# A change to a kernel

A Trainium2 kernel in Tile. Each change is traced through the code before it is run; then its result is given, and at the end why.

## The inputs

From the reference program:

~~~python
D_MODEL = 2048
BATCH = 1
SEQ = 256
DEPTH = 1
DEC_BATCH = 8
DEC_SEQ = 8
PAST_LEN = 1024
PAGE_SIZE = 128
D_CONV = D_MODEL // 2
CONV_WIDTH = 3
HEAD_DIM = 64
N_HEADS = (D_MODEL // 2) // HEAD_DIM
N_KV_HEADS = N_HEADS // 4
GROUP = N_HEADS // N_KV_HEADS
D_ATTN = N_HEADS * HEAD_DIM
D_KV = N_KV_HEADS * HEAD_DIM
WINDOW = 128
NUM_BUCKETS = 32
MAX_DISTANCE = 128
D_FF = -(-8 * D_MODEL // (3 * 256)) * 256
EPS = 1e-6
SPLIT_SIZES = (D_CONV, D_CONV, D_CONV, D_ATTN, D_KV, D_KV, D_MODEL, D_MODEL)
D_IN_PROJ = 3 * D_CONV + D_ATTN + 2 * D_KV + 2 * D_MODEL
kernel_name = 'hybrid_shortconv_swa_sink_decoder_step'
_drawn_inputs = setup_inputs
def setup_inputs(seed: int = 0) -> dict:
    key = jax.random.key(seed)
    ks = jax.random.split(key, 20)
    f32 = jnp.float32
    wc = min(WINDOW, PAST_LEN)
    def nrm(k, shape, scale):
        return jax.random.normal(k, shape, f32) * scale
    return {
        'x_prompt': nrm(ks[0], (BATCH, SEQ, D_MODEL), 1.0),
        'x_sample': nrm(ks[1], (DEC_BATCH, DEC_SEQ, D_MODEL), 1.0),
        'cache_k': nrm(ks[2], (DEPTH, DEC_BATCH, wc, N_KV_HEADS, HEAD_DIM), 1.0),
        'cache_v': nrm(ks[3], (DEPTH, DEC_BATCH, wc, N_KV_HEADS, HEAD_DIM), 1.0),
        'state_conv': nrm(ks[4], (DEPTH, DEC_BATCH, CONV_WIDTH - 1, D_CONV), 1.0),
        'rel_bias': nrm(ks[5], (NUM_BUCKETS, N_HEADS), 0.5),
        'w_in': nrm(ks[6], (DEPTH, D_MODEL, D_IN_PROJ), D_MODEL ** -0.5),
        'w_conv': nrm(ks[7], (DEPTH, CONV_WIDTH, D_CONV), CONV_WIDTH ** -0.5),
        'w_conv_out': nrm(ks[8], (DEPTH, D_CONV, D_MODEL), D_CONV ** -0.5),
        'sinks': nrm(ks[9], (DEPTH, N_HEADS), 0.5),
        'w_attn_out': nrm(ks[10], (DEPTH, D_ATTN, D_MODEL), D_ATTN ** -0.5),
        'w_o': nrm(ks[11], (DEPTH, D_MODEL, D_MODEL), D_MODEL ** -0.5),
        'g_mix': 1.0 + nrm(ks[12], (DEPTH, D_MODEL), 0.02),
        'g_ffn': 1.0 + nrm(ks[13], (DEPTH, D_MODEL), 0.02),
        'w_gate': nrm(ks[14], (DEPTH, D_MODEL, D_FF), D_MODEL ** -0.5),
        'w_up': nrm(ks[15], (DEPTH, D_MODEL, D_FF), D_MODEL ** -0.5),
        'w_down': nrm(ks[16], (DEPTH, D_FF, D_MODEL), D_FF ** -0.5),
        'g_final': 1.0 + nrm(ks[17], (D_MODEL,), 0.02),
    }
def setup_inputs(seed=0):
    import zlib
    import numpy as np
    out = dict(_drawn_inputs(seed))
    spreads = {}
    factors = {'sinks': 8.0, 'g_ffn': 4.149, 'g_final': 2.825}
    for name, (base, spread) in spreads.items():
        noise = np.random.default_rng([zlib.crc32(name.encode()), seed]).standard_normal(out[name].shape)
        drawn = base * np.exp(spread * noise) if base else spread * noise
        out[name] = __import__('jax').numpy.asarray(drawn.astype(out[name].dtype))
    for name, factor in factors.items():
        out[name] = (out[name] * factor).astype(out[name].dtype)
    return out
~~~

## The kernel

This version passes the check below. Parts that the changes do not touch are left out, as marked.

~~~python
import math
from contextlib import ExitStack
import concourse.bass as bass
import concourse.tile as tile
from concourse import mybir
from concourse._compat import with_exitstack
F32 = mybir.dt.float32
F32R = mybir.dt.float32r
AF = mybir.ActivationFunctionType
ALU = mybir.AluOpType
AX = mybir.AxisListType
PSUM = bass.MemoryType.PSUM
D = 2048
TP, NB, TS = 256, 8, 8
T = TP + NB * TS
DC = 1024
NH, NKV, HD, GRP = 16, 4, 64, 4
DKV = NKV * HD
WIN = 128
NBK = 32
FF = 5632
EPS = 1e-6
NEG = -1.0e30
P = 128
KC = D // P
CW = 256
KT = 4
O_B, O_C, O_H, O_Q = 0, DC, 2 * DC, 3 * DC
O_GC = O_Q + NH * HD
O_GA = O_GC + D
EL = 384
VX = 16 + KC * T
LAG = 3
VW = 16
E0 = D - 512
TR = T - P
NS = 5
JS = T // NS
NP = 8
JT = T // NP
JR = P // NP
JM = 2 * JT - JR
XB = [1] * 4 + [2] * 6
LEAD_X, LEAD_C, LEAD_A, LEAD_M, LEAD_F, LEAD_L = 16, 8, 8, 24, 40, 48
TOK = [(0, 128), (128, 128), (256, 64)]
@with_exitstack
def hybrid_layer(ctx: ExitStack, tc: tile.TileContext, a: dict, o: list):
# ... lines 48 to 52 left out
    cst = ctx.enter_context(tc.tile_pool(name="cst", bufs=1))
    wp = ctx.enter_context(tc.tile_pool(name="wp", bufs=3))
    wk = ctx.enter_context(tc.tile_pool(name="wk", bufs=2))
    acc = ctx.enter_context(tc.tile_pool(name="acc", bufs=4, space=PSUM))
    aux_p = ExitStack()
    aux = [aux_p.enter_context(tc.tile_pool(name="aux", bufs=4, space=PSUM))]
    dr = ctx.enter_context(tc.tile_pool(name="dr", bufs=1, space=bass.MemoryType.DRAM))
    def ps_acc(name):
        return acc.tile([P, 512], F32, tag="acc", name=name)
    def ps_aux(name):
        return aux[0].tile([P, 512], F32, tag="aux", name=name)
    uid = [0]
    def u(s):
        uid[0] += 1
        return f"{s}_{uid[0]}"
    def after(*marks):
        es = ExitStack()
        for m in marks:
            es.enter_context(tc.issue_after(m.ins))
        return es
    UL = TP + 2 + NB * (TS + 2)
    def tmp(tag, name):
        return wk.tile([P, UL], F32, tag=tag, name=u(name))
    def raw_tile():
        return wp.tile([P, KT, CW], F32, tag="wraw", name=u("wraw"), bufs=4)
    def placed(ap):
        return ap.rearrange("p (s j) -> p s j", s=NP)
    def turns(ap):
        return ap.rearrange("p s (i b) -> p i s b", b=4)
    def fives(ap):
        return ap.rearrange("p (s j) -> p s j", s=NS)
    def rows_in(flat, lead, step, at):
        def row(k):
            return fives(flat[:, lead:lead + NS * step])[:, :, at(k):at(k) + JS]
        return row
    def row_tiles(pool, names, n, lead, tags=None):
        step = n * JS + 16
        size = -(-(lead + NS * step) // JS) * JS
        tiles = [pool.tile([P, size], F32R, tag=t, name=n_) for n_, t in zip(names, tags or names)]
        return [rows_in(t, lead, step, lambda k: k * JS) for t in tiles]
    def part_tiles():
        hi = wp.tile([P, KT, CW], F32R, tag="whi", name=u("whi"), bufs=3)
        lo = wp.tile([P, KT, CW], F32R, tag="wlo", name=u("wlo"), bufs=3)
        return hi, lo
    def split_to(hi, lo, src):
        last["hi"] = nc.scalar.activation(hi, src, AF.Copy)
        last["lo"] = nc.vector.tensor_sub(lo, src, hi.bitcast(F32))
    def load_cols(w, k0, n, c0, behind=()):
        raw = raw_tile()
        mark["load"] = nc.sync.dma_start(raw[:, :n, :], w[c0 // CW, :, k0:k0 + n, :])
        hi, lo = part_tiles()
        with after(*behind):
            split_to(hi[:, :n, :], lo[:, :n, :], raw[:, :n, :])
        return hi, lo
    mark = {}
    side_work = [None]
    pending = []
    last = {}
    def tick():
        if side_work[0] is not None:
            with after(*last.values()):
                next(side_work[0], None)
    def passes(order, end):
        seq, low = [], []
        for k, c in order:
            if end and low and low[-1][1] != c:
                seq, low = seq + low, []
            seq += [(k, c, 0), (k, c, 1)]
            low.append((k, c, 2))
            if len(low) > LAG:
                seq.append(low.pop(0))
        return seq + low
    def product(load, nk, xh, xl, name, tiles=None, loaded=None):
        ps = [ps_acc(u(name)) for _ in range(2)]
        k0 = 0
        for n in tiles or [min(KT, nk - k) for k in range(0, nk, KT)]:
            hi, lo = load(k0, n)
            if loaded:
                loaded()
            order = [(k, c) for k in range(n) for c in range(2)]
            if k0 + n == nk:
                order.sort(key=lambda kc: kc[1])
            for k, c, i in passes(order, k0 + n == nk):
                kc = k0 + k
                w, x = ((hi, xh), (hi, xl), (lo, xh))[i]
                last["mm"] = nc.tensor.matmul(
                    turns(fives(ps[c][:, :T])), w[:, k, c * P:(c + 1) * P], turns(x(kc)),
                    start=(kc == 0 and i == 0), stop=(kc == nk - 1 and i == 2),
                )
            k0 += n
            while pending:
                with after(last["lo"], last["mm"]):
                    pending.pop(0)()
            tick()
        return ps
    def two_parts(src, tags=("ta", "tb")):
        n = src.shape[-1]
        hi, lo = (wk.tile([P, UL], F32R, tag=t, name=u("part"))[:, :n] for t in tags)
        nc.scalar.activation(hi, src, AF.Copy)
        nc.vector.tensor_sub(lo, src, hi.bitcast(F32))
        return hi, lo
    def over_partitions(out, parts):
        for i, x in enumerate(parts):
            nc.tensor.matmul(out, ones_r, x, start=i == 0, stop=i == 1)
    def flip(ap):
        *rest, (step, n) = ap.ap
        return bass.AP(ap.tensor, ap.offset + (n - 1) * step, [*rest, (-step, n)])
    ident = cst.tile([P, P], F32, name="ident")
    ones = cst.tile([P, 1], F32, name="ones")
    ones_r = cst.tile([P, P], F32R, name="ones_r")
    nc.vector.memset(ones, 1.0)
    nc.vector.tensor_copy(ones_r, ones.to_broadcast([P, P]))
    st_sb = cst.tile([P, 8, 2 * NB], F32, name="st_sb")
    sink_bc = cst.tile([P, NH], F32, name="sink_bc")
    nsink = cst.tile([P, NH], F32, name="nsink")
    sink_s = cst.tile([P, 1], F32, name="sink_s")
    bias_s = cst.tile([P, WIN + TS], F32, name="bias_s")
    blk = cst.tile([64, NB], F32, name="blk")
    rb = cst.tile([P, T], F32, name="rb")
    rbsq = cst.tile([P, T], F32, name="rbsq")
    rbq = cst.tile([P, T], F32, name="rbq")
    def rstd_of(ss, shape, name, pool, out=None):
        v = pool.tile(shape, F32, tag=f"rs_v{shape[1]}", name=u(name))
        nc.vector.tensor_scalar(v, ss, 1.0 / D, EPS, op0=ALU.mult, op1=ALU.add)
        return inv_root(v, shape, name, pool, out)
    def inv_root(v, shape, name, pool, out=None):
        s = pool.tile(shape, F32, tag=f"rs_s{shape[1]}", name=u(name))
        r = pool.tile(shape, F32, tag=f"rs_r{shape[1]}", name=u(name))
        last["root"] = nc.scalar.activation(s, v, AF.Sqrt)
        nc.vector.reciprocal(r, s)
        nc.vector.scalar_tensor_tensor(s, r, -0.5, r, op0=ALU.mult, op1=ALU.mult)
        nc.vector.tensor_mul(s, s, v)
        out = r if out is None else out
        last["inv"] = nc.vector.scalar_tensor_tensor(out, s, 1.5, r, op0=ALU.add, op1=ALU.mult)
        return out
    def sum_root(ss, shape, name, pool):
        v, s, r = (pool.tile(shape, F32, name=name + x) for x in "vsr")
        nc.scalar.activation(s, ss, AF.Sqrt, bias=eps, scale=1.0 / D)
        nc.scalar.activation(v, ss, AF.Identity, bias=eps, scale=1.0 / D)
        nc.vector.reciprocal(r, s)
        nc.vector.scalar_tensor_tensor(s, r, -0.5, r, op0=ALU.mult, op1=ALU.mult)
        nc.vector.tensor_mul(s, s, v)
        nc.vector.scalar_tensor_tensor(r, s, 1.5, r, op0=ALU.add, op1=ALU.mult)
        return r
    xp = ctx.enter_context(tc.tile_pool(name="xp", bufs=1))
    xh, xl = row_tiles(xp, ("xh_t", "xl_t"), KC, LEAD_X, ("xh", "xl"))
    xv = xp.tile([P, VX + 56], F32, name="xv")
    g_mix, g_ffn, wcv, g_fin = xv[:, 0:VW], xv[:, VX:VX + 16], xv[:, VX + 16:VX + 40], xv[:, VX + 40:]
    hT = xv[:, VW:VX].rearrange("p (k t) -> p k t", k=KC)
    e_scr = dr.tile([NH, EL], F32, name="e_scr")
    def in_pair(c0, name, **kw):
        return product(lambda k0, n: load_cols(w_in, k0, n, c0), KC, xh, xl, name, **kw)
    zp = ExitStack()
    zz = zp.enter_context(tc.tile_pool(name="zz", bufs=1, side="right"))
    qs = zz.tile([P, 2, NB, GRP * TS], F32, name="qs")
    kT = zz.tile([P, 2, T], F32, name="kT")
    vT = zz.tile([P, 2, T], F32, name="vT")
    vn = [zz.tile([P, DKV], F32, name=f"vn{t}") for t in range(3)]
    xacc = zz.tile([P, T], F32, name="xacc")
    rel = zz.tile([NBK, NH], F32, name="rel")
    oh = zz.tile([NBK, WIN], F32, name="oh")
    rel_r = zz.tile([NBK, 2, NH], F32R, name="rel_r")
    oh_r = zz.tile([NBK, WIN], F32R, name="oh_r")
    sp = ExitStack()
    st = sp.enter_context(tc.tile_pool(name="st", bufs=1))
    def x_load(i, eng=nc.sync):
        c0, c1 = (VW + sum(XB[:j]) * T if 0 < j < len(XB) else j and VX + 56 for j in (i, i + 1))
        return eng.dma_start(xv[:, c0:c1], a["x_v"][:, c0:c1])
    x_load(0)
    first_w = wp.tile([P, KT // 2, 2 * DKV], F32, tag="wraw", name="first_w", bufs=4)
    nc.scalar.dma_start(first_w[:, 0, 0:CW], w_kv[0, :, 0, 0:CW])
    nc.sync.dma_start(first_w[:, 0, CW:], w_kv[0, :, 0, CW:])
    behind = x_load(1, nc.scalar)
    first_root = st.tile([P, 1], F32, name="first_root")
    nc.gpsimd.memset(ident, 0.0)
    nc.gpsimd.affine_select(
        out=ident, in_=ident, compare_op=ALU.not_equal, fill=1.0, base=0, pattern=[[-1, P]],
        channel_multiplier=1,
    )
    wm = ps_aux("wm")
    one = lambda n: nc.const_aps.tensor(1.0, [P, n], mybir.dt.bfloat16)
    for n in [CW] * 15 + [P] * 7:
        nc.tensor.matmul(wm[:, :n], one(P), one(n), start=True, stop=True)
    def x_prep(kc):
        if kc == 0:
            m1 = nc.vector.tensor_scalar(xh(kc), fives(hT[:, kc, :]), g_mix[:, kc:kc + 1], None, op0=ALU.mult)
        else:
            m1 = nc.scalar.activation(xh(kc), fives(hT[:, kc, :]), AF.Copy, scale=g_mix[:, kc:kc + 1])
        m2 = nc.vector.scalar_tensor_tensor(
            xl(kc), fives(hT[:, kc, :]), g_mix[:, kc:kc + 1], xh(kc).bitcast(F32),
            op0=ALU.mult, op1=ALU.subtract,
        )
        mark[kc] = (m1, m2)
    CK = 2 * DKV
    def load_kv(k0, n):
        raw = first_w if k0 == 0 else wp.tile([P, KT // 2, CK], F32, tag="wraw", name=u("wraw"), bufs=4)
        if k0 == 0:
            with after(behind):
                nc.scalar.activation(first_root, ones, AF.Sqrt)
        else:
            nc.sync.dma_start(raw[:, :n, :], w_kv[0, :, k0:k0 + n, :])
        hi = wp.tile([P, KT // 2, CK], F32R, tag="whi", name=u("whi"), bufs=3)
        lo = wp.tile([P, KT // 2, CK], F32R, tag="wlo", name=u("wlo"), bufs=3)
        with after(*mark[k0]):
            if k0 == 0:
                for c0, c1 in ((0, P), (P, CW), (CW, CK)):
                    last["hi"] = nc.scalar.activation(hi[:, 0, c0:c1], raw[:, 0, c0:c1], AF.Copy)
                last["lo"] = nc.vector.tensor_sub(lo[:, 0, :], raw[:, 0, :], hi[:, 0, :].bitcast(F32))
            elif k0 == 4:
                for k in range(n):
                    split_to(hi[:, k, :], lo[:, k, :], raw[:, k, :])
            else:
                split_to(hi[:, :n, :], lo[:, :n, :], raw[:, :n, :])
        return hi, lo
    def kv_product(tiles, x_after):
        ps = [ps_acc(u("kv")) for _ in range(4)]
        k0 = 0
        x_prep(0)
        for i, n in enumerate(tiles):
            hi, lo = load_kv(k0, n)
            if i == 0:
                x_prep(1)
            for b in x_after.get(i, ()):
                x_load(b)
            order = [(k, c) for k in range(n) for c in range(4)]
            if k0 + n == KC:
                order.sort(key=lambda kc: kc[1])
            seq = passes(order, k0 + n == KC)
            if i == 0:
                seq.sort(key=lambda kcm: kcm[2])
            for k, c, m in seq:
                kc = k0 + k
                if k0 and (k, c, m) == (0, 3 if n > 1 else 1, 0) and k0 + n < KC:
                    for kk in range(tiles[i + 1]):
                        x_prep(k0 + n + kk)
                    tick()
                w, x = ((hi, xh), (hi, xl), (lo, xh))[m]
                last["mm"] = nc.tensor.matmul(
                    turns(fives(ps[c][:, :T])), w[:, k, c * P:(c + 1) * P], turns(x(kc)),
                    start=(kc == 0 and m == 0), stop=(kc == KC - 1 and m == 2),
                )
            k0 += n
            if i == 0:
                tick()
        return ps
    sk = a["sinks"]
    gate = st.tile([P, 1], F32, name="gate")
    def small_loads():
        behind = nc.gpsimd.tensor_copy(gate, xh(7)[:, 0, 0:1].bitcast(F32))
        with after(behind):
            nc.gpsimd.dma_start(rel, a["rel_bias"])
            nc.gpsimd.dma_start(oh, a["c_onehot"])
            nc.gpsimd.dma_start(sink_bc, sk[0].partition_broadcast(P))
            nc.gpsimd.dma_start(sink_s, bass.AP(sk.tensor, sk.offset, [[1, NH], [0, TS], [1, 1]]))
            nc.gpsimd.dma_start(st_sb, a["state_t"])
            nc.gpsimd.dma_start(blk, a["c_block"])
    def squares(*chunks):
        for k in chunks:
            t = tmp("t" + "abcd"[k % 4], "sq")[:, :T] if k else xacc
            nc.scalar.activation(t, hT[:, k, :], AF.Square)
            if k:
                nc.vector.tensor_add(xacc, xacc, t)
    def start_rest():
        yield
        squares(0)
        yield
        squares(1)
        yield
        squares(2)
        yield
        squares(3)
        for k in range(4, 12, 2):
            yield
            if k == 6:
# ... lines 327 to 339 left out
        def tile(shape, dtype, tag, name):
            return tmp({"v": "tb", "s": "tc", "r": "td"}[tag[3]], name)[:, :shape[1]]
    def first_norm():
        squares(12, 13, 14, 15)
        nc.vector.tensor_scalar(nsink, sink_bc, -1.0, None, op0=ALU.mult)
        e_sb = pr.tile([P, 2, 2 * WIN], F32, tag="w", name="e_sb", bufs=1).rearrange("p g k -> p (g k)")[:NH, :EL]
# ... lines 346 to 369 left out
    yy = yp.enter_context(tc.tile_pool(name="yy", bufs=1))
    cv_h, cv_l = row_tiles(yy, ("cv_h", "cv_l"), 8, LEAD_C)
    at_row = 2 * NS * JS + JS
    at_t = yy.tile([P, LEAD_A + 8 * at_row + 16], F32R, name="at_t")
    def at_rows(part):
        return [rows_in(at_t, LEAD_A + ch * at_row, 2 * JS + 16, lambda _: part * JS)(0) for ch in range(8)]
    at_h, at_l = (rows.__getitem__ for rows in (at_rows(0), at_rows(1)))
    g18 = yy.tile([P, 8, 2 + 2 * NB], F32, name="g18")
    pr_p = ExitStack()
    pr = pr_p.enter_context(tc.tile_pool(name="pr", bufs=1, side="right"))
    k2 = pr.tile([P, NKV, 2, TP], F32R, name="k2")
    k2h, k2l = k2[:, :, 0], k2[:, :, 1]
    sides = pr.tile([P, 2, WIN], F32, name="sides")
# ... lines 383 to 388 left out
    def q2(ch, par):
        o = LEAD_A + ch * at_row + par * TP
        return at_t[:, o:o + TP]
    def kv_natural(t):
# ... lines 393 to 400 left out
        if t > 0:
            kn = pr.tile([P, 4, WIN], F32, tag="s", name=u("kn"), bufs=3).rearrange("p g k -> p (g k)")[:, :DKV]
# ... lines 403 to 411 left out
    def cache_shift():
        for b in range(0, NB, 2):
            for dst, src in ((nk_s, a["cache_k"]), (nv_s, a["cache_v"])):
                with after(mark["load"]):
                    nc.sync.dma_start(
                        dst[0, b:b + 2, 0:WIN - TS].rearrange("b t h d -> t b (h d)"),
                        src[0, b:b + 2, TS:WIN].rearrange("b t h d -> t b (h d)"),
                    )
                yield
    def bias_load(kv, gp):
        bias = pr.tile([P, 2, 2 * WIN], F32, tag="bias", name=u("bias"), bufs=2)
        nc.gpsimd.dma_start(
            bias,
            bass.AP(
                e_scr.tensor, e_scr.offset + (kv * GRP + gp * 2) * EL, [[1, P], [EL, 2], [1, 2 * WIN]]
            ),
        )
        return bias
    def prompt_scores(kv, gp, bias):
        j, par = kv // 2, kv % 2
        s = pr.tile([P, 4, WIN], F32, tag="s", name=u("s"), bufs=3)
# ... lines 433 to 443 left out
        w = pr.tile([P, 2, 2 * WIN], F32, tag="w", name=u("w"), bufs=1)
        nc.vector.tensor_add(w, ps1.rearrange("p (g k) -> p g k", g=2), flip(bias))
        nc.vector.tensor_max(s[:, 2:4], w[:, :, 0:WIN], w[:, :, WIN:2 * WIN])
        p0 = ps0.rearrange("p (g two k) -> p g two k", g=2, two=2)
        nc.vector.tensor_add(s[:, 0:2], p0[:, :, 0], flip(bias[:, :, 0:WIN]))
        nc.vector.tensor_add(s[:, 0:2], p0[:, :, 1], s[:, 0:2])
        return s
    def prompt_softmax(kv, gp, s):
        h0 = kv * GRP + gp * 2
        mx = wk.tile([P, 2, 2], F32, tag="mx", name=u("mx"))
        den = wk.tile([P, 2, 2], F32, tag="den", name=u("den"))
        es = wk.tile([P, 2, 2], F32, tag="es", name=u("es"))
# ... lines 456 to 461 left out
        for n in range(4):
            b, g = n // 2, n % 2
            nc.scalar.activation(
                s[:, n], s[:, n], AF.Exp, bias=mx[:, b, g:g + 1], accum_out=den[:, b, g:g + 1]
            )
        nc.scalar.activation(es, es, AF.Exp)
        return den, es
    def prompt_norm(s, den, es):
        nc.vector.tensor_add(den, den, es)
        nc.vector.reciprocal(den, den)
        for n in range(4):
            nc.vector.tensor_scalar(s[:, n], s[:, n], den[:, n // 2, n % 2:n % 2 + 1], None, op0=ALU.mult)
    def prompt_pt(s):
        pt = pr.tile([P, 3, 2 * WIN], F32, tag="pT", name=u("pT"), bufs=4)
# ... lines 476 to 500 left out
    def two_to(dh, dl, src):
        nc.scalar.activation(dh, src, AF.Copy)
        nc.vector.tensor_sub(dl, src, dh.bitcast(F32))
    def prompt_attention():
        units = [(j * 2 + par, gp) for j in range(2) for gp in range(2) for par in range(2)]
        bias, sc, sm, pts = {}, {}, {}, {}
        bias[0] = bias_load(*units[0])
        for i in range(len(units) + 3):
            if i < len(units):
                if i + 1 < len(units):
                    bias[i + 1] = bias_load(*units[i + 1])
                sc[i] = prompt_scores(*units[i], bias.pop(i))
                yield
                sm[i] = prompt_softmax(*units[i], sc[i])
# ... lines 515 to 526 left out
    def sample_attention(sm):
        kf = sm.tile([P, NB, 2, W2], F32, name="kf")
        for h in range(0, NB, 2):
            nc.gpsimd.dma_start(kf[:, h:h + 2, :, 0:WIN], a["cache_kt"][:, h:h + 2])
        s = sm.tile([P, NB, W2], F32, name="s_s")
# ... lines 532 to 555 left out
        def vals(b):
            cv = sm.tile([P, DKV], F32, tag="ckv", name=u("cv"), bufs=8)
            nc.gpsimd.dma_start(cv, a["cache_v"][0, b].rearrange("t h d -> t (h d)"))
            return cv
        cvs = {b: vals(b) for b in range(NB)}
        mx = wk.tile([P, NB], F32, tag="smx", name="smx")
        den = wk.tile([P, NB], F32, tag="sden", name="sden")
        es = wk.tile([P, NB], F32, tag="ses", name="ses")
# ... lines 564 to 567 left out
        for b in range(NB):
            nc.scalar.activation(
                s[:, b, :], s[:, b, :], AF.Exp, bias=mx[:, b:b + 1], accum_out=den[:, b:b + 1]
            )
        nc.scalar.activation(es, es, AF.Exp)
        yield
        nc.vector.tensor_add(den, den, es)
        nc.vector.reciprocal(den, den)
        for b in range(NB):
            nc.vector.tensor_scalar(s[:, b, :], s[:, b, :], den[:, b:b + 1], None, op0=ALU.mult)
        pn = sm.tile([P, NB, TS], F32, name="pnew")
        nc.vector.tensor_copy(pn, s[:, :, WIN:W2])
        yield
        ptw = sm.tile([P, NB * P], F32, name="ptw")
# ... lines 582 to 588 left out
        pns = sm.tile([64, P], F32, name="pns")
        nc.vector.tensor_copy(pns, pp[:64, 0:P])
        ptn = sm.tile([64, NB, P], F32, name="ptn")
# ... lines 592 to 623 left out
    def keys_twice():
        for kv in range(NKV):
            j, r0 = kv // 2, kv % 2 * 64
            src = kT[r0:r0 + 64, j, 0:TP]
            for o0 in (r0, 64 - r0):
                nc.scalar.activation(k2h[o0:o0 + 64, kv, :], src, AF.Copy)
            for o0 in (r0, 64 - r0):
                nc.vector.tensor_sub(k2l[o0:o0 + 64, kv, :], src, k2h[r0:r0 + 64, kv, :].bitcast(F32))
            yield
    def kv_work():
        yield from first_norm()
        for t in range(3):
            kv_natural(t)
        yield
        yield from keys_twice()
    def attention():
        yield from prompt_attention()
        pr_p.close()
        with tc.tile_pool(name="sm", bufs=1, side="right") as sm:
            yield from sample_attention(sm)
# ... lines 644 to 663 left out
    for cp in range(4):
# ... lines 665 to 672 left out
        for c in range(2):
# ... lines 674 to 686 left out
            n = UL - 2
            nc.scalar.activation(cv[:, :n], ue[:, 0:n], AF.Copy, scale=wcv[:, ch:ch + 1])
            for jj in (1, 2):
                nc.vector.scalar_tensor_tensor(
# ... lines 691 to 713 left out
    mm = mp_.enter_context(tc.tile_pool(name="mm", bufs=1, side="right"))
    m_h, m_l = row_tiles(mm, ("m_h", "m_l"), KC, LEAD_M)
    def conv_state():
        nc.gpsimd.dma_start(ncv, g18)
        yield
        yield from cache_shift()
# ... lines 720 to 745 left out
    hp = ctx.enter_context(tc.tile_pool(name="hp", bufs=1))
    hacc = hp.tile([P, T], F32, name="hacc")
    rb2 = hp.tile([P, T], F32, name="rb2")
    hh, hl = row_tiles(xp, ("hh_t", "hl_t"), KC, LEAD_X, ("xh", "xl"))
    for mp in range(8):
# ... lines 751 to 755 left out
        for c in range(2):
            k = mp * 2 + c
            nc.vector.tensor_add(hT[:, k, :], ps[c][:, :T], hT[:, k, :])
            nc.scalar.activation(hh(k), fives(hT[:, k, :]), AF.Copy, scale=g_ffn[:, k:k + 1])
            nc.vector.scalar_tensor_tensor(
                hl(k), fives(hT[:, k, :]), g_ffn[:, k:k + 1], hh(k).bitcast(F32),
# ... lines 762 to 771 left out
    aux[0] = ctx.enter_context(tc.tile_pool(name="aux2", bufs=3, space=PSUM))
    row_p = ctx.enter_context(tc.tile_pool(name="row_p", bufs=1, space=PSUM))
    rowacc = row_p.tile([P, 512], F32, name="rowacc")
    fp = ctx.enter_context(tc.tile_pool(name="fp", bufs=1))
    op = ctx.enter_context(tc.tile_pool(name="op", bufs=1))
    FH = (28, 16)
    A_ALL = NP * (FH[0] * JM + 32) + LEAD_L + FH[0] * P
    def nudge():
        x, w = (bass.AP(r.tensor, r.offset, [list(r.ap[0]), [1, P]]) for r in (hh(0), hl(0)))
        nc.tensor.matmul(ps_aux(u("nudge"))[:, :P], w, x, start=True, stop=True)
    ylow = op.tile([P, E0], F32, name="ylow")
    def a_rows(half):
        nf = FH[half]
        per = nf // 2
        step = per * JM + 16
        flat = fp.tile([P, LEAD_F + A_ALL], F32R, tag="at", name=u("a_t"))[:, LEAD_F:]
        ends = [2 * NP * step + LEAD_L + i * nf * P for i in range(3)]
        def move(k):
            g = k // per * NP * step
            return placed(flat[:, g:g + NP * step])[:, :, k % per * JM:(k % per + 1) * JM]
        low, first = (lambda k, e=e: flat[:, e + k * P:e + (k + 1) * P] for e in ends[:2])
        return move, low, first, flat[:, ends[2]:] if half else None
    def parts_of(row):
        return placed(row[:, 0:P]), placed(row[:, P:])
    def h_parts(k):
        return parts_of(hT[:, k, :])
    def down(half, c0):
        nf, f0 = FH[half], half * FH[0]
        ps = [ps_acc(u("dn")) for _ in range(4)]
        low = ps_aux(u("dl")) if c0 < E0 else rowacc
        sets = [[k] for k in range(0, nf, 2)]
        sets[-2:] = [sets[-2] + sets[-1]]
        for i, k0s in enumerate(sets):
            parts = {}
            for k0 in k0s:
                raw = wp.tile([P, 2, 512], F32, tag="wraw", name=u("wraw"), bufs=4)
                nc.sync.dma_start(raw, w_d[c0 // 512, :, f0 + k0:f0 + k0 + 2, :])
                hi = wp.tile([P, 2, 512], F32R, tag="whi", name=u("whi"), bufs=3)
                lo = wp.tile([P, 2, 512], F32R, tag="wlo", name=u("wlo"), bufs=3)
                split_to(hi, lo, raw)
                for j in range(2):
                    parts[k0 + j] = (hi[:, j, :], lo[:, j, :])
            end = i == len(sets) - 1
            order = [(k, c) for k in parts for c in range(4)]
            if end or i == 0:
                order.sort(key=lambda kc: kc[1])
            for k, c, m in passes(order, end):
                cs = slice(c * P, (c + 1) * P)
                if m == 0:
                    nc.tensor.matmul(
                        turns(placed(ps[c])), parts[k][0][:, cs], turns(a_move(k)), start=k == 0, stop=False
                    )
                elif m == 1 and c == 0:
                    nc.tensor.matmul(
                        low, a_low(k), parts[k][0], start=k == 0, stop=k == nf - 1 and c0 < E0
                    )
                elif m == 2:
                    last["mm"] = nc.tensor.matmul(
                        turns(placed(ps[c])[:, :, 0:JT]), parts[k][1][:, cs], turns(a_move(k)[:, :, 0:JT]),
                        start=False, stop=k == nf - 1,
                    )
            if pending and i % 2 == 1:
                with after(last["lo"], last["mm"]):
                    pending.pop(0)()
        mark["out"] = []
        for c in range(4):
            k = c0 // P + c
            got, (first, rest) = placed(ps[c]), h_parts(k)
            nc.vector.tensor_add(first, first, got[:, :, 0:JR])
            nc.vector.tensor_add(rest, rest, got[:, :, JR:JT])
            mark["out"].append(nc.vector.tensor_add(rest, rest, got[:, :, JT:]))
        if c0 < E0:
            ys = ylow[:, c0:c0 + 512]
            if half == 0:
                nc.scalar.activation(ys, low, AF.Copy)
            else:
                nc.vector.tensor_add(ys, low, ys)
    for half in range(2):
        f0 = 0 if half == 0 else FH[0]
        nf = FH[half]
        a_move, a_low, a_first, free = a_rows(half)
        for fpair in range(nf // 2):
            c0 = (f0 + fpair * 2) * P
            if half == 0 and fpair == 1:
                nudge()
            psg = product(
                lambda k0, n: load_cols(w_g, k0, n, c0), KC,
                hh, hl, "fg",
            )
            if half == 0 and fpair == 0:
                pss = ps_aux("pss2")
                over_partitions(pss[:, :T], two_parts(hacc, ("tc", "td")))
                rstd_of(pss[:, :T], [P, T], "r2", hp, out=rb2)
            gs = []
            for c in range(2):
                t, t2 = tmp("ta", "gs")[:, :T], tmp("tb", "sg")[:, :T]
                nc.vector.tensor_mul(t, psg[c][:, :T], rb2)
                last["sig"] = nc.scalar.activation(t2, t, AF.Sigmoid)
                nc.vector.tensor_mul(t, t, t2)
                nc.vector.tensor_mul(t, t, rb2)
                gs.append(t)
            if half == 1 and fpair == 0:
                nudge()
            psu = product(
                lambda k0, n: load_cols(w_u, k0, n, c0), KC,
                hh, hl, "fu",
            )
            for c in range(2):
                nc.vector.tensor_mul(gs[c], psu[c][:, :T], gs[c])
                f = fpair * 2 + c
                (first, rest), row = parts_of(gs[c]), a_move(f)
                nc.scalar.activation(row[:, :, JR:JT], rest, AF.Copy)
                last["hi"] = nc.scalar.activation(row[:, :, 0:JR], first, AF.Copy)
                nc.vector.tensor_sub(row[:, :, JT:], rest, row[:, :, JR:JT].bitcast(F32))
                last["lo"] = nc.vector.tensor_sub(placed(a_low(f)), first, row[:, :, 0:JR].bitcast(F32))
                if half == 1:
                    nc.scalar.activation(a_first(f), gs[c][:, 0:P], AF.Copy)
        if half == 1:
            ya = xp.tile([P, 2, D], F32, tag="xh", name="ya")
            y0, gfb = ya[:, 0, :], ya[:, 1, :]
            nc.gpsimd.dma_start(gfb, a["g_final"].partition_broadcast(P))
            ssf = op.tile([P, 4], F32, name="ssf")
            yacc = op.tile([P, TR], F32, name="yacc")
            def row_squares(i, src):
                jk = op.tile([P, 512], F32, tag="jk", name=u("jk"))
                nc.scalar.activation(
                    jk[:, :src.shape[-1]], src, AF.Square, scale=D ** -0.5, accum_out=ssf[:, i:i + 1]
                )
            def rows_of(c0):
                pt = ps_aux(u("fa"))
                for c in range(4):
                    nc.tensor.transpose(pt[:, c * P:(c + 1) * P], hT[:, c0 // P + c, 0:P], ident)
                y = y0[:, c0:c0 + 512]
                nc.vector.tensor_add(y, pt, ylow[:, c0:c0 + 512])
                row_squares(c0 // 512, y)
                nc.vector.tensor_mul(y, y, gfb[:, c0:c0 + 512])
            def rest_square(k):
                sq = tmp("td", "sq")[:, :TR] if k else yacc
                nc.scalar.activation(sq, hT[:, k, P:T], AF.Square)
                return sq
            def rest_factor(k):
                rest = hT[:, k, P:T]
                last["hi"] = nc.scalar.activation(rest, rest, AF.Copy, scale=g_fin[:, k:k + 1])
            def rest_of(chunks):
                for k in chunks:
                    sq = rest_square(k)
                    if k:
                        nc.vector.tensor_add(yacc, yacc, sq)
                    rest_factor(k)
            warm = op.tile([P, 1], F32, name="warm")
            eps = op.tile([P, 1], F32, name="eps")
            nc.vector.memset(eps, EPS)
            with after(last["sig"]):
                nc.scalar.activation(warm, ones, AF.Sqrt)
        for c0 in range(0, D if half == 0 else E0, 512):
            down(half, c0)
            if half == 1:
                pending.append(lambda c0=c0: rows_of(c0))
                pending.append(lambda c0=c0: rest_of(range(c0 // P, c0 // P + 4)))
    nf = FH[1]
    es = slice(E0, D)
    held = []
    more = xp.tile([P, 5 * KT * CW], F32R, tag="xl", name="more")
    blocks = [t[:, i * KT * CW:(i + 1) * KT * CW].rearrange("p (k n) -> p k n", k=2) for t in (free, more) for i in range(5)]
    for j in range(nf // 2):
        raw = wp.tile([P, 2, 512], F32, tag="wraw", name=u("wraw"), bufs=4)
        nc.sync.dma_start(raw, w_d[E0 // 512, :, FH[0] + 2 * j:FH[0] + 2 * j + 2, :])
        if j < 5:
            hi, lo = blocks[2 * j:2 * j + 2]
        else:
            hi = wp.tile([P, 2, 512], F32R, tag="whi", name=u("whi"), bufs=3)
            lo = wp.tile([P, 2, 512], F32R, tag="wlo", name=u("wlo"), bufs=3)
        with after(*(mark["out"][j:j + 1] if j == 2 else mark["out"][3:] if j > 2 else ())):
            split_to(hi, lo, raw)
        held += [(hi[:, i, :], lo[:, i, :]) for i in range(2)]
    ps = [ps_acc(u("dn")) for _ in range(4)]
    sets = [(k, k + 1) for k in range(0, nf, 2)]
    sets[-2:] = [sets[-2] + sets[-1]]
    for i, ks in enumerate(sets):
        end = i == len(sets) - 1
        order = [(k, c) for k in ks for c in range(4)]
        if end or i == 0:
            order.sort(key=lambda kc: kc[1])
        for k, c, m in passes(order, end):
            cs = slice(c * P, (c + 1) * P)
            if m == 0:
                nc.tensor.matmul(
                    turns(placed(ps[c])[:, :, JR:]), held[k][0][:, cs], turns(a_move(k)[:, :, JR:]),
                    start=k == 0, stop=k == nf - 1,
                )
            elif m == 2:
                last["mm"] = nc.tensor.matmul(
                    turns(placed(ps[c])[:, :, 0:JT]), held[k][1][:, cs], turns(a_move(k)[:, :, 0:JT]),
                    start=False, stop=k == nf - 1, skip_group_check=True,
                )
        if pending and i % 2 == 1:
            with after(last["lo"], last["mm"]):
                pending.pop(0)()
    s3, h3, v, s, r = (op.tile([P, 1], F32, name=n) for n in ("s3", "h3", "vf", "sf", "rr"))
    nc.vector.tensor_reduce(s3, ssf[:, 0:3], axis=AX.X, op=ALU.add)
    nc.vector.tensor_scalar(s3, s3, EPS, None, op0=ALU.add)
    nc.vector.tensor_scalar(h3, s3, -0.5, None, op0=ALU.mult)
    sqs = []
    for c in range(4):
        k = E0 // P + c
        got, (first, rest) = placed(ps[c]), h_parts(k)
        with after(*(last[n] for n in ("lo", "out") if n in last)):
            nc.vector.tensor_add(rest, rest, got[:, :, JR:JT])
            last["out"] = nc.vector.tensor_add(rest, rest, got[:, :, JT:])
        sqs.append(rest_square(k))
        with after(last["out"]):
            if c:
                nc.vector.tensor_add(yacc, yacc, sqs[c - 1])
            if c < 2:
                last["out"] = nc.vector.tensor_add(first, first, got[:, :, 0:JR])
    nc.vector.tensor_add(yacc, yacc, sqs[3])
    for c in (2, 3):
        k = E0 // P + c
        first, _ = h_parts(k)
        nc.vector.tensor_add(first, first, placed(ps[c])[:, :, 0:JR])
    for c in range(4):
        rest_factor(E0 // P + c)
    for k in range(nf):
        (wh, wl), xhk, xlk = held[k], a_first(k), a_low(k)
        for m, x in enumerate((xhk, xlk)):
            last["mm"] = nc.tensor.matmul(rowacc, x, wh, start=False, stop=k == nf - 1 and m == 1)
        if k == 3:
            with after(last["mm"]):
                pn = ps_aux("pn")
                nc.tensor.matmul(pn[:, :TR], ones_r.bitcast(F32), yacc, start=True, stop=True)
                for c in range(4):
                    last["mm"] = nc.tensor.matmul(
                        rowacc[:, c * P:(c + 1) * P], hT[:, E0 // P + c, 0:P], ident, start=False, stop=False,
                        is_transpose=True,
                    )
    rf = sum_root(pn[:, :TR], [P, TR], "rn", op)
    yqs = [raw_tile().rearrange("p k n -> p (k n)")[:, :5 * TR].rearrange("p (k t) -> p k t", t=TR) for _ in range(4)]
    ahead = ()
    for k0, k1 in ((0, 3), (3, 5), (5, 8), (8, 10), (10, 13), (13, 15), (15, KC)):
        yq = yqs[k0 // 5][:, k0 % 5:k0 % 5 + k1 - k0]
        with after(*ahead):
            ahead = (nc.vector.tensor_mul(yq, hT[:, k0:k1, P:T], rf.unsqueeze(1).to_broadcast([P, k1 - k0, TR])),)
        nc.sync.dma_start(y_r[:, k0:k1, :], yq)
    row_squares(3, rowacc)
    part = ssf[:, 3:4]
    nc.scalar.activation(s, part, AF.Sqrt, bias=s3)
    nc.vector.scalar_tensor_tensor(v, part, -0.5, h3, op0=ALU.mult, op1=ALU.add)
    nc.vector.reciprocal(r, s)
    nc.vector.scalar_tensor_tensor(v, r, r, v, op0=ALU.mult, op1=ALU.mult)
    nc.vector.scalar_tensor_tensor(r, v, 1.5, r, op0=ALU.add, op1=ALU.mult)
    mul = lambda a0, a1: nc.vector.tensor_scalar(y0[:, a0:a1], y0[:, a0:a1], r, None, op0=ALU.mult)
    act = lambda a0, a1: nc.scalar.activation(y0[:, a0:a1], y0[:, a0:a1], AF.Copy, scale=r)
    send = lambda a0, a1: nc.sync.dma_start(y_0[:, a0:a1], y0[:, a0:a1])
    mul(0, 256)
    act(768, 1152)
    send(0, 256)
    mul(256, 768)
    act(1152, E0)
    send(256, 768)
    nc.scalar.dma_start(y_0[:, 768:E0], y0[:, 768:E0])
    nc.vector.scalar_tensor_tensor(y0[:, es], rowacc, r, gfb[:, es], op0=ALU.mult, op1=ALU.mult)
    send(E0, D)
_INS = ['x_v', 'cache_k', 'cache_kt', 'cache_v', 'state_t', 'rel_bias', 'w_in', 'w_kv',
        'w_conv_out', 'sinks', 'w_attn_out', 'w_o', 'w_gate', 'w_up', 'w_down', 'g_final']
_OUTS = [(P, D), (P, KC, T - P), (1, 1, WIN, NKV, HD), (1, 1, WIN, NKV, HD),
         (1, NB, WIN, NKV, HD), (1, NB, WIN, NKV, HD), (P, 8, 2 + 2 * NB)]
def _bucket(dist):
    half = NBK // 2
    if dist < half:
        return dist
    return min(half + int(math.log(dist / half) / math.log(WIN / half) * (NBK - half)), NBK - 1)
def kernel(**inputs):
    import numpy as _np
    import concourse.bacc as _bacc
    import concourse.tile as _tile
    from concourse import mybir as _mybir
    from concourse.bass_utils import run_bass_kernel_spmd as _run
    onehot = _np.zeros((NBK, WIN), _np.float32)
    for c in range(WIN):
        onehot[_bucket(c), c] = 1.0
    block = _np.zeros((64, NB), _np.float32)
    for r in range(64):
        block[r, r // TS] = 1.0
    def by_feature(rows):
        return _np.asarray(rows).T.reshape(-1, P, rows.shape[0]).transpose(1, 0, 2)
    x = _np.concatenate([_np.asarray(inputs[n]).reshape(-1, D) for n in ("x_prompt", "x_sample")])
    vec = _np.concatenate([_np.asarray(inputs[n]).reshape(-1, P) for n in ("g_mix", "g_ffn", "w_conv", "g_final")])
    inputs["x_v"] = _np.concatenate([vec.T[:, :16], by_feature(x).reshape(P, -1), vec.T[:, 16:]], axis=1)
    inputs["state_t"] = by_feature(_np.asarray(inputs["state_conv"]).reshape(2 * NB, DC))
    inputs["cache_kt"] = _np.asarray(inputs["cache_k"]).reshape(NB, WIN, 2, P).transpose(3, 0, 2, 1)
    def by_block(w, n=CW):
        return w.reshape(-1, P, w.shape[1] // n, n).transpose(2, 1, 0, 3)
    w = _np.asarray(inputs["w_in"])[0]
    heads = _np.arange(NH * HD).reshape(2, 2, 4, HD).transpose(0, 2, 1, 3).reshape(-1)
    o_q, o_k, o_gc = 3 * DC, 3 * DC + NH * HD, 3 * DC + NH * HD + 2 * DKV
    inputs["w_in"] = by_block(_np.concatenate([w[:, :o_q], w[:, o_q + heads], w[:, o_gc:]], axis=1))
    inputs["w_kv"] = by_block(w[:, o_k:o_gc], 2 * DKV)
    inputs["w_attn_out"] = by_block(_np.asarray(inputs["w_attn_out"])[0][heads])
    for n in ("w_conv_out", "w_o", "w_gate", "w_up"):
        inputs[n] = by_block(_np.asarray(inputs[n])[0])
    inputs["w_down"] = by_block(_np.asarray(inputs["w_down"])[0], 512)
    nc = _bacc.Bacc("TRN2", target_bir_lowering=False, num_devices=1)
    arrays, args, outs = {}, {}, []
    for name, v in [(n, inputs[n]) for n in _INS] + [("c_onehot", onehot), ("c_block", block)]:
        v = _np.ascontiguousarray(v)
        arrays[f"in_{name}_dram"] = v
        args[name] = nc.dram_tensor(f"in_{name}_dram", v.shape, _mybir.dt.from_np(v.dtype), kind="ExternalInput").ap()
    for i, shape in enumerate(_OUTS):
        outs.append(nc.dram_tensor(f"out_{i}_dram", shape, F32, kind="ExternalOutput").ap())
    with _tile.TileContext(nc) as tc:
        hybrid_layer(tc, args, outs)
    r = _run(nc, [arrays], core_ids=[0])
    res = [r.results[0][f"out_{i}_dram"] for i in range(len(_OUTS))]
    ncv = _np.asarray(res.pop()).transpose(2, 1, 0)
    rest = _np.asarray(res[1]).transpose(2, 1, 0).reshape(T - P, D)
    res[:2] = _np.concatenate([res[0], rest[:TP - P]])[None], rest[TP - P:].reshape(NB, TS, D)
    res.insert(4, ncv[:2].reshape(1, 1, 2, DC))
    return (*res, ncv[2:].reshape(1, NB, 2, DC))
~~~

## The check

Each version is built for the chip and then run in the instruction-level simulator with its race detector on. The run must end, and the outputs must be finite and agree with the reference within bounds. A version can fail by a data race, a semaphore race, a deadlock, NaN or inf, wrong values, a read of memory that it has not written, or a refusal by the build. The simulator fills memory that was never written with NaN and refuses most reads of bytes that still belong to an earlier tile. Tile gives a tile its slot at its first write; tiles of one tag take their slots in the order in which the code first writes them, while other ready work may be reordered; a deadlock over slots is found when the kernel is built. The race detector takes semaphore waits and drains, with what follows from them, as order. Queue order serves between TensorE's matmuls and transposes, except in the row-tile case below; on another engine it does not order a compute instruction's write after an earlier compute instruction's read, whatever the distance. It also counts as data races, when nothing orders them, two engines on one PSUM bank and 32-partition quadrant, reads included; two matmuls from different row tiles of one tiling mode into one bank and quadrant; and two Pool instructions in which different Q7 cores both read or both write the same 16 partitions, the cores being counted from each operand's start partition. A wait on an engine's compute instruction covers its earlier compute instructions. Most reads of SBUF or PSUM bytes last written under another tensor's name are refused, padding included.

## Change 1, to the kernel above

~~~diff
--- before.py
+++ after.py
@@ -187,7 +187,7 @@
         return out
     def sum_root(ss, shape, name, pool):
         v, s, r = (pool.tile(shape, F32, name=name + x) for x in "vsr")
-        nc.scalar.activation(s, ss, AF.Sqrt, bias=eps, scale=1.0 / D)
+        nc.scalar.activation(r, ss, AF.Ln, bias=eps, scale=1.0 / D)
         nc.scalar.activation(v, ss, AF.Identity, bias=eps, scale=1.0 / D)
         nc.vector.reciprocal(r, s)
         nc.vector.scalar_tensor_tensor(s, r, -0.5, r, op0=ALU.mult, op1=ALU.mult)
~~~

### Trace

1. The diff has one hunk, in `sum_root`. The first ScalarE activation changes its output from `s` to `r` and its function from `AF.Sqrt` to `AF.Ln`; bias `eps` and scale `1.0 / D` stay. Buffers touched: the tiles `rnv`, `rns`, `rnr` of pool `op` (`bufs=1`, shape [P, TR] = [128, 192], F32). No PSUM bank, tag or index changes; the input is still `pn[:, :TR]`.

2. Who calls it. `rf = sum_root(pn[:, :TR], [P, TR], "rn", op)` is the only printed call. The names are `"rn" + x` for x in "vsr", so `rnv`, `rns`, `rnr`. Each has its own name, hence its own default or name-derived slot in `op`; nothing else printed carries those names (the scalars are `vf`, `sf`, `rr`).

3. Lines after the change, in order:
 - `nc.scalar.activation(r, ss, AF.Ln, bias=eps, scale=1.0 / D)` writes r = ln(ss/D + eps).
 - `nc.scalar.activation(v, ss, AF.Identity, ...)` writes v = ss/D + eps.
 - `nc.vector.reciprocal(r, s)` reads `s`, writes `r`.
 - `scalar_tensor_tensor(s, r, -0.5, r, ...)` writes `s` = -0.5 r².
 - `tensor_mul(s, s, v)`, then `scalar_tensor_tensor(r, s, 1.5, r, ...)`.

4. Question: who writes `s` before `reciprocal(r, s)` reads it? In the old code the Sqrt activation did. In the new code no line between `pool.tile` and the reciprocal writes `s`; the first write of `s` is the following `scalar_tensor_tensor`. The unit is a fresh tile made by `pool.tile(shape, F32, name=name + x)`, so its bytes were not written under this name.

5. Could the diff be a partial view, with an `Exp` with scale -0.5 elsewhere finishing the rsqrt? The hunk header says 7 lines to 7 lines, one replaced, and the subsequent `reciprocal(r, s)` line is shown as context. No later hunk exists. So the Ln result in `r` is overwritten by the reciprocal and never read.

6. What does the read of `s` meet? Tile gives a tile its slot at its first write. `s` is read by the reciprocal with no prior write, so it has no slot at that moment in program order. Two outcomes: the builder refuses the read of a tile that was never allocated, or it gives the tile an address and the simulator meets bytes never written, or bytes that an earlier tile held. Either way the fault is a read of memory never written. The check lists this as its own failure, "a read of memory that it has not written".

7. Could `s` happen to lie over written bytes that are valid for it? `op` is opened after earlier pools such as `zz`, `pr` and `mm`; some of those may have been closed and their space reused. The check refuses most reads of bytes last written under another tensor's name, this VectorE read among them, so reused bytes give the same class. Bytes never used hold NaN. A NaN would then reach `r` and `y_r`, but the unwritten read is met before the output.

8. Scheduling: does Tile order the reciprocal behind anything? Its data dependencies are WAW on `r` after the Ln, and none on `s`. The next VectorE line writes `s` after reading `r`, with a WAR against the reciprocal's read of `s`. So there is no cycle by data: reciprocal waits for Ln, the next instruction for reciprocal. A deadlock over slots would need a slot that is never released; the three `op` tiles of `sum_root`, with unique names and `bufs=1`, each take one slot with no earlier holder, so no wait for a release forms within their tags.

9. Legality of the new instruction. ScalarE may read PSUM `pn` and write SBUF; `eps` is a [P, 1] tile set by `nc.vector.memset(eps, EPS)` in the half 1 branch, before the call. `eps` inside `sum_root` resolves to the enclosing function's variable, as the Identity line already needs. `Ln` is in the Trainium skill's list of activation functions for ScalarE, with exp and ln sharing a set. The later `nc.scalar.activation(s, part, AF.Sqrt, bias=s3)` then needs another table load, which the compiler inserts; that costs time only. The argument ss/D + eps is positive, so Ln is finite.

10. The other users of the neighbourhood: the outer `s` in `s3, h3, v, s, r = (...)` is a different variable from the local `s`, and it is written by `activation(s, part, AF.Sqrt, bias=s3)` before its `reciprocal(r, s)`. That path is untouched. `rf` feeds `tensor_mul(yq, hT[:, k0:k1, P:T], rf...)` and so output `y_r`, so the bad read is live, not dead code.

11. Weighing. The certain fault on every schedule is `nc.vector.reciprocal(r, s)` reading `rns` with no writer before it. A NaN in `y_r` would be its consequence if the read itself were let through, and a build-time refusal for the unallocated tile is the other alternative. The forecast is a read of memory that was never written, met first at that reciprocal.

Verdict before the run: it reads memory that it has not written, or goes out of bounds (chance of passing: 2 in 100).

### Result

The version read memory that it had not written, or went out of bounds.

~~~text
RuntimeError: Attempt to read data for sbuf tensor rns_15783 (id: 1743) accessed memory that's potentially conflicting with
  - m_l_3298 (line 91, id: 399)
~~~

## Trying a fix

Steps 4 and 7 found it: rns_15783 (id 1743) is the local `s`, unwritten when `reciprocal(r, s)` reads bytes of m_l_3298 (line 91, id 399). To keep the change's logarithm, the repair must turn it into the inverse root; an `Exp` with scale -0.5 in the reciprocal's place does.

~~~diff
--- before.py
+++ after.py
@@ -190,5 +190,5 @@
         nc.scalar.activation(r, ss, AF.Ln, bias=eps, scale=1.0 / D)
         nc.scalar.activation(v, ss, AF.Identity, bias=eps, scale=1.0 / D)
-        nc.vector.reciprocal(r, s)
+        nc.scalar.activation(r, r, AF.Exp, scale=-0.5)
         nc.vector.scalar_tensor_tensor(s, r, -0.5, r, op0=ALU.mult, op1=ALU.mult)
         nc.vector.tensor_mul(s, s, v)
~~~

`r` becomes exp(-0.5 ln v), the inverse root, and `s` is first written by the `scalar_tensor_tensor` that follows, so no read precedes its write. The Newton step shrinks the error of the two table functions. The in-place `Exp` has a precedent in `prompt_softmax`. No tile is added and the PSUM reads stay on ScalarE. The small remaining risk is the error of the two table functions; support for `AF.Ln` is settled by the failed run, which was built and reached the reciprocal behind it. Chance of passing: 93 in 100.

The patched version passed the check.

The run confirms that the `Exp` in the reciprocal's place yields outputs within bounds and that the build and simulator accept `AF.Ln`; the patched version was not run on a chip. The patch cures the fault: `s` is written before it is read. It keeps the change's logarithm and gives up only the VectorE reciprocal in `sum_root`. No other printed line shows the same slip.

## Why change 1 failed

The check's rule decides: most reads of bytes that still belong to an earlier tile are refused, and this one was. Before the change, `activation(s, ss, AF.Sqrt, ...)` wrote `s` ahead of the reciprocal.

By the code alone, a chip would be harmed too: the reciprocal would overwrite the logarithm with the inverse of leftover bytes. One refinement step does not recover an inverse root from an arbitrary start, and `rf` scales every column of `y_r`.

The trace in hindsight. The forecast was right, and step 4 decided it. Step 7 named `mm` among the pools whose space could be reused; the message's conflicting tile comes from that pool.

Step 8's "with no earlier holder" holds for the slots within their tags, not for the bytes: those bytes had one, in a pool closed before. That no deadlock arises still stands, since the version was built and reached the simulator.

The result settles the doubt in step 6: the builder gave the tile an address and did not refuse it. It also settles step 7's choice between untouched bytes and reused ones in favour of reused. Step 11 is therefore too sure in "A NaN in `y_r` would be its consequence": the bytes held values of an earlier tile, so a read that was let through could give wrong numbers without a NaN. Step 9's view that `Ln` is legal here is borne out by the patched version, which keeps that line and passes.

To carry over. When a change moves an instruction's output to another tile, check each later read of the old tile for a writer that still comes first, and check that the value in the new tile is read before it is overwritten.
